# A change to a kernel

A Trainium2 kernel in raw Bass. Each change is traced through the code before it is run; then its result is given, and at the end why.

## The inputs

From the reference program:

~~~python
D_MODEL = 1024
BATCH = 1
SEQ = 1024
DEPTH = 1
D_MIX = 2 * D_MODEL
SSD_INNER = D_MIX // 2
SSD_HEAD_DIM = 64
SSD_HEADS = SSD_INNER // SSD_HEAD_DIM
SSD_GROUPS = 2
SSD_HEADS_PER_GROUP = SSD_HEADS // SSD_GROUPS
SSD_STATE = 128
CONV_WIDTH = 4
CONV_DIM = SSD_INNER + 2 * SSD_GROUPS * SSD_STATE
CHUNK = 128
POOL_WINDOWS = (2, 4, 8, 16)
POOL_WIDTH = D_MIX - SSD_INNER
POOL_GROUP_DIM = POOL_WIDTH // len(POOL_WINDOWS)
IN_PROJ_DIM = SSD_INNER + CONV_DIM + SSD_HEADS + POOL_WIDTH
MEM_LEN = 256
XATTN_HEADS = 4
XATTN_HEAD_DIM = D_MODEL // XATTN_HEADS
D_FF = int(math.ceil((8 * D_MODEL / 3) / 256) * 256)
EPS = 1e-6
DEPTH_2 = 2
GRID_W = 64
Q_BLOCK = 128
HEAD_DIM = 64
ROPE_THETA = 10000.0
A_HEADS = 8
A_KV_HEADS = 2
A_GROUPS = A_HEADS // A_KV_HEADS
A_Q = A_HEADS * HEAD_DIM
A_KV = A_KV_HEADS * HEAD_DIM
A_OUT = A_Q
B_HEADS = 8
B_NOPE = 64
B_ROPE = 32
B_V = 64
B_Q_LORA = 256
B_KV_LORA = 128
B_OUT = B_HEADS * B_V
C_HEADS = 16
C_KV_HEADS = 4
WINDOW = 128
def setup_inputs(seed=0):
    out = dict(first_inputs(seed))
    for name, value in second_inputs(seed + 1).items():
        if name != "x":
            out[name + "_2"] = value
    return out
def setup_inputs(seed=0):
    import zlib
    import numpy as np
    out = dict(_drawn_inputs(seed))
    spreads = {}
    factors = {'mix_norm': 2.966,
     'conv_b': 3.408,
     'd_skip': 8.0,
     'ssd_norm': 5.334,
     'pool_scale': 5.722,
     'xattn_norm': 8.0,
     'mem_norm': 8.0,
     'ffn_norm': 5.015,
     'final_norm': 2.715,
     'norm_w_2': 8.0,
     'ada_b_2': 4.521,
     'a_q_norm_2': 8.0,
     'a_k_norm_2': 8.0,
     'b_q_lora_norm_2': 8.0,
     'b_kv_lora_norm_2': 8.0,
     'b_w_uq_2': 3.525,
     'b_w_uk_2': 3.68,
     'c_sink_2': 8.0,
     'final_norm_2': 2.834}
    for name, (base, spread) in spreads.items():
        noise = np.random.default_rng([zlib.crc32(name.encode()), seed]).standard_normal(out[name].shape)
        drawn = base * np.exp(spread * noise) if base else spread * noise
        out[name] = __import__('jax').numpy.asarray(drawn.astype(out[name].dtype))
    for name, factor in factors.items():
        out[name] = (out[name] * factor).astype(out[name].dtype)
    return out
~~~

## The kernel

This version passes the check below. Parts that the changes do not touch are left out, as marked.

~~~python
import numpy as np
import concourse.bass as bass
from concourse import mybir
from concourse.alu_op_type import AluOpType as ALU
ACT = mybir.ActivationFunctionType
F32 = mybir.dt.float32
F32R = mybir.dt.float32r
AX = mybir.AxisListType.X
S = 1024
D = 1024
EPS = 1e-6
FF = 2816
# ... lines 13 to 23 left out
    def up(self, key=None):
        self.n += self.by
        if key is not None:
            assert self.table.get(key, self.n) == self.n, key
            self.table[key] = self.n
        return self.sem, self.by
    def to(self, key):
        return self.sem, self.table.get(key, 1) if self.sem is None else self.table[key]
# ... lines 32 to 34 left out
    def wait_ge(self, sem, value):
        return self
    def then_inc(self, sem, by):
        return self
    def matmul(self, *a, **k):
        return self
# ... lines 41 to 54 left out
        self.w_hi, self.w_lo, self.mm, self.hi, self.lo = m["w_hi"], m["w_lo"], m["mm"], m["hi"], m["lo"]
# ... lines 56 to 65 left out
VECS = {}
# ... lines 67 to 86 left out
class Kernel:
    def __init__(self, dr, sb, ps):
        self.dr, self.sb, self.P, self.T = dr, sb, ps, sb["T"]
        self.H, self.XH, self.XL = sb["H"], sb["XH"], sb["XL"]
        self.AH, self.AL = sb["AH"], sb["AL"]
        self.order, self.no, self.end, self.count, self.tiles, self.ring = [], {}, {}, {}, {}, 0
# ... lines 93 to 95 left out
    def vec(self, name, i=0, rows=slice(0, 128)):
        a = VECS[name][0]
        return self.sb["vecs"][rows, a + i:a + i + 1]
# ... lines 99 to 118 left out
        self.no[name] = len(self.order)
# ... lines 120 to 122 left out
        dr = self.dr
# ... lines 124 to 182 left out
    def halves(self, i):
        kb, n = self.order[i].shape[1], self.order[i].shape[2]
        return (self.sb[w][i % 2][:, 0:kb * n].rearrange("p (k n) -> p k n", k=kb) for w in ("wh", "wl"))
# ... lines 186 to 208 left out
    def pe_place(self, e, slot):
        for count, key in self.emptied[slot]:
            e.wait_ge(*count.to(key))
# ... lines 212 to 217 left out
        e.matmul(out, wh, xh, start=first, stop=False)
        e.matmul(out, wh, xl, start=False, stop=False)
        return e.matmul(out, wl, xh, start=False, stop=last)
    def tile(self, stage, j, tokens=S):
        slot, m = self.tiles[stage, j]
        return self.P[slot][0:m, 0:tokens]
    def pe_first_pair(self, e, stage, xh, xl, ready, emptied, between):
        halves, slots = [], []
# ... lines 226 to 248 left out
    def pe_linear(self, e, stage, xh, xl, ready, emptied, tokens=S, width=128, between=None, paired=False,
# ... lines 250 to 253 left out
        for n in range(j, self.count[stage][0] if upto is None else upto):
            i = self.no[stage, n]
            wh, wl = self.halves(i)
# ... lines 257 to 259 left out
            for c0 in range(0, cols, width):
                slot, m = self.tiles[stage, j]
# ... lines 262 to 279 left out
    def pe_last_by_halves(self, e, stage, xh, xl, emptied, inside):
        n = self.count[stage][0] - 1
        i = self.no[stage, n]
        wh, wl = self.halves(i)
        kb, slot = self.order[i].shape[1], self.tiles[stage, n][0]
# ... lines 285 to 297 left out
    def pe_pair_by_halves(self, e, stage, name, emptied, inside, between=None):
        XH, XL = self.XH, self.XL
        halves = [tuple(self.halves(self.no[stage, j])) for j in range(2)]
# ... lines 301 to 303 left out
        for h, j, k in steps:
            ts = slice(512 * h, 512 * h + 512)
            if (h, k) == (0, 0):
                e.wait_ge(*self.s.w_hi.to(self.no[stage, j]))
                e.wait_ge(*self.s.w_lo.to(self.no[stage, j]))
# ... lines 309 to 311 left out
            wh, wl = halves[j]
# ... lines 313 to 320 left out
    def pe_linear_t(self, e, stage, xh, xl, blocks, emptied):
        for j in range(self.count[stage][0]):
            i = self.no[stage, j]
            wh, wl = self.halves(i)
            kb, n = self.order[i].shape[1], self.order[i].shape[2]
            slot = self.tiles[stage, j][0]
# ... lines 327 to 350 left out
    def act_square(self, e, name, i, src, scale=1.0):
        if i > 2:
            e.wait_ge(*self.s.dve.to((name, "sum", i - 2)))
        e.activation(self.T[i % 2 if i else 2], src, ACT.Square, scale=scale).then_inc(*self.s.act.up((name, "sq", i)))
    def dve_square(self, e, name, i):
        if i:
            e.wait_ge(*self.s.act.to((name, "sq", i)))
# ... lines 358 to 360 left out
    def pe_roots(self, e, name, sq, done, m=8, kb=1):
# ... lines 362 to 389 left out
    def dve_diagonal(self, e, name, v, diag, m):
        d = diag[:, 0:128 * m].rearrange("p (c l) -> p c l", l=128)
        e.wait_ge(*self.s.dve.here())
        e.tensor_tensor(d, self.con("ident").unsqueeze(1).to_broadcast([128, m, 128]),
                        v.unsqueeze(2).to_broadcast([128, m, 128]), ALU.mult).then_inc(*self.s.dve.up((name, "diag")))
    def pe_spread(self, e, name, diag, m=8):
# ... lines 396 to 400 left out
        ins.then_inc(*self.s.mm.up((name, "spread")))
        self.emptied[3] = [(self.s.act, (name, "r"))]
    def act_spread(self, e, name, r, m=8):
        e.wait_ge(*self.s.mm.to((name, "spread")))
        e.activation(r[:, 0:128 * m], self.P[3][:, 0:128 * m], ACT.Copy).then_inc(*self.s.act.up((name, "r")))
    def pe_rstd(self, e, name, sq, done, m=8, kb=1):
# ... lines 407 to 411 left out
    def dve_rstd(self, e, name, sq, n=D, m=8):
        self.dve_diagonal(e, name, self.dve_roots(e, name, m, 0, n), sq, m)
    def half_of(self, h):
        return slice(512 * h, 512 * h + 512)
# ... lines 416 to 429 left out
    def dve_half_diagonal(self, e, name, diag, h, eps=EPS):
# ... lines 431 to 443 left out
        e.tensor_tensor(diag[:, self.half_of(h)].rearrange("p (c l) -> p c l", l=128),
                        self.con("ident").unsqueeze(1).to_broadcast([128, 4, 128]),
                        v.unsqueeze(2).to_broadcast([128, 4, 128]), ALU.mult).then_inc(*self.s.dve.up((name, "diag", h)))
    def pe_half_spread(self, e, name, diag, h):
        e.wait_ge(*self.s.dve.to((name, "diag", h)))
        e.matmul(self.P[3][:, self.half_of(h)], self.con("ones"), diag[:, self.half_of(h)], start=True,
                 stop=True).then_inc(*self.s.mm.up((name, "spread", h)))
    def dve_half_scaled(self, e, norm, name, gain, h, k):
        if k == 0:
            e.wait_ge(*self.s.mm.to((norm, "spread", h)))
# ... lines 454 to 456 left out
        ts = self.half_of(h)
        e.scalar_tensor_tensor(out=self.T[k % 2][:, ts], in0=self.H[:, k, ts], scalar=gain(k), in1=self.P[3][:, ts],
                               op0=ALU.mult, op1=ALU.mult).then_inc(*self.s.dve.up((name, k) if h else (name, k, 0)))
    def act_half_shifted(self, e, name, layer, h, k):
        ts = self.half_of(h)
        e.wait_ge(*self.s.dve.to((name, k) if h else (name, k, 0)))
        e.activation(self.XH[:, k, ts], self.T[k % 2][:, ts], ACT.Identity,
                     bias=self.mod(layer, 0, k)).then_inc(*self.s.hi.up((name, k) if h else (name, k, 0)))
    def dve_half_low(self, e, name, layer, h, k):
        ts, key = self.half_of(h), (name, k) if h else (name, k, 0)
        e.wait_ge(*self.s.hi.to(key))
        e.scalar_tensor_tensor(out=self.XL[:, k, ts], in0=self.T[k % 2][:, ts], scalar=self.mod(layer, 0, k),
                               in1=self.XH[:, k, ts].bitcast(F32), op0=ALU.add,
# ... lines 470 to 476 left out
    def act_start(self, e):
# ... lines 478 to 482 left out
        for k in range(8):
            e.wait_ge(*self.s.h[k].to("x"))
            e.activation(self.sb["RAWH"][:, k, :], self.H[:, k, :], ACT.Copy,
                         scale=self.vec("mix_norm", k)).then_inc(*self.s.hi.up(("raw", k)))
            self.act_square(e, "n0", k, self.H[:, k, :])
    def dve_start(self, e):
# ... lines 489 to 492 left out
        for k in range(8):
            e.wait_ge(*self.s.hi.to(("raw", k)))
            e.scalar_tensor_tensor(out=self.sb["RAWL"][:, k, :], in0=self.H[:, k, :], scalar=self.vec("mix_norm", k),
# ... lines 496 to 508 left out
    def act_z0(self, e):
        def empty(e, j):
# ... lines 511 to 516 left out
            for k in {1: range(4), 2: range(4, 8)}.get(j, ()):
                e.wait_ge(*self.s.dve.to(("x1", k)))
                e.activation(self.XH[:, k, :], self.T[(2, 0, 1)[k % 3]], ACT.Copy).then_inc(*self.s.hi.up(("x1", k)))
# ... lines 520 to 522 left out
    def dve_z0(self, e):
# ... lines 524 to 529 left out
        def low(e, k):
            e.wait_ge(*self.s.hi.to(("x1", k)))
            e.tensor_tensor(self.XL[:, k, :], self.T[(2, 0, 1)[k % 3]], self.XH[:, k, :].bitcast(F32),
                            ALU.subtract).then_inc(*self.s.lo.up(("x1", k)))
        def empty(e, j):
# ... lines 535 to 537 left out
            for k in blocks:
# ... lines 539 to 542 left out
                e.scalar_tensor_tensor(out=self.T[(2, 0, 1)[k % 3]], in0=self.H[:, k, :],
                                       scalar=self.vec("mix_norm", k), in1=self.T[3], op0=ALU.mult,
# ... lines 545 to 553 left out
    def pe_pool(self, e):
        sb = self.sb
        def v(g):
            self.pe_linear(e, ("v", g), self.XH, self.XL, self.x1_ready, lambda j: [(self.s.act, ("v", g, j))])
# ... lines 558 to 573 left out
    def act_pool(self, e):
# ... lines 575 to 589 left out
        def mix(g):
            def empty(e, j):
# ... lines 592 to 594 left out
                e.activation(sb["pool_y"][:, :], self.tile(("mix", g), j), ACT.Copy,
                             scale=self.vec("pool_scale", 2 * g + j)).then_inc(*self.s.act.up(("py", g, j)))
# ... lines 597 to 666 left out
    def pe_z1(self, e):
        self.pe_linear(e, "z1", self.XH, self.XL, self.x1_ready, lambda j: [(self.s.act, ("z", 5 + j))])
# ... lines 669 to 689 left out
    def pe_conv(self, e):
        self.pe_linear(e, "dt", self.XH, self.XL, self.x1_ready, lambda j: [(self.s.act, "dt")])
        between = {3: self.pe_mem_norm, 10: self.pe_dt_tokens}
        self.pe_linear(e, "conv", self.XH, self.XL, self.x1_ready, lambda n: [(self.s.act, ("ct", n))], between=between)
        self.pe_linear(e, "z2", self.XH, self.XL, self.x1_ready, lambda j: [(self.s.act, ("z", 6 + j))])
    def act_conv(self, e):
        sb = self.sb
        e.wait_ge(*self.s.dve.to("conv"))
        def dt(e, j):
            e.wait_ge(*self.s.mm.to(("dt", 0)))
            e.activation(sb["DT"][:, :], self.tile("dt", 0), ACT.Identity,
                         bias=self.vec("dt_bias", rows=slice(0, 16))).then_inc(*self.s.act.up("dt"))
        def end(e, n):
            j = 8 + n if n < 4 else n - 4
            e.wait_ge(*self.s.dve.to(("ca", n)))
            if j < 8:
                e.activation(sb["XS"][:, j, :], sb["conv_a"][:, :], ACT.Silu,
                             bias=self.vec("conv_b", j)).then_inc(*self.s.act.up(("xs", j)))
            else:
                e.activation(sb["BC"][:, j - 8, :], sb["conv_a"][:, :], ACT.Silu,
                             bias=self.vec("conv_b", j)).then_inc(*self.s.act.up(("bc", j - 8)))
# ... lines 711 to 724 left out
        def gate(e, j):
# ... lines 726 to 732 left out
            self.act_weights(e, self.no["so", j])
        for j in range(2):
            gate(e, j)
    def dve_conv(self, e):
# ... lines 737 to 741 left out
        def empty(e, n):
# ... lines 743 to 746 left out
            e.tensor_scalar(CA, c[:, 0:1024], self.vec("conv_w", 4 * j), None, ALU.mult).then_inc(*self.s.dve.up())
            for i in range(1, 4):
                e.wait_ge(*self.s.dve.here())
                e.scalar_tensor_tensor(out=CA, in0=c[:, i:1024 + i], scalar=self.vec("conv_w", 4 * j + i), in1=CA,
# ... lines 751 to 757 left out
    def sp_conv(self, e):
        self.sp_weights(e, self.no["conv", 4])
# ... lines 760 to 763 left out
        self.sp_weights(e, self.no["conv", 7])
        e.wait_ge(*self.s.act.to("mem"))
        e.dma_start(self.dr["mT"], self.sb["ME0"][:, :, :]).then_inc(*self.s.me.up("out"))
        self.sp_weights(e, self.no["z2", 0])
        e.wait_ge(*self.s.dt.to("rows"))
        self.sp_rows(e, 0)
        self.sp_weights(e, self.no["so", 0])
# ... lines 771 to 774 left out
        self.sp_weights(e, self.no["so", 2])
# ... lines 776 to 784 left out
    def act_mem_norm(self, e):
        self.act_rstd(e, "nm", self.sb["MR"][:, :], m=2)
        e.wait_ge(*self.s.dve.to("mem"))
        for k in range(8):
            x = self.sb["ME0"][:, k, :]
            e.activation(x, x, ACT.Copy, scale=self.vec("mem_norm", k)).then_inc(*self.s.act.up("mem" if k == 7 else None))
    def dve_mem_norm(self, e):
# ... lines 792 to 794 left out
        e.tensor_tensor(ME, ME, self.sb["MR"][:, :].unsqueeze(1).to_broadcast([128, 8, 256]),
                        ALU.mult).then_inc(*self.s.dve.up("mem"))
    def act_softplus(self, e):
        q1, q2, q3, _ = self.sb["dtq"]
# ... lines 799 to 804 left out
    def dve_softplus(self, e):
        q1, q2, _, _ = self.sb["dtq"]
# ... lines 807 to 812 left out
    def dve_dt_log(self, e):
        _, q2, _, q4 = self.sb["dtq"]
# ... lines 815 to 832 left out
    def act_dt_end(self, e):
        e.activation(self.sb["A1"][:, :], self.vec("a_log", rows=slice(0, 16)), ACT.Exp).then_inc(*self.s.act.up("a"))
# ... lines 835 to 862 left out
    def dve_dt_diagonals(self, e):
        dd = self.sb["dtq"][3][:, 0:128].rearrange("h (c g) -> h c g", c=8)
        e.wait_ge(*self.s.act.to("dec"))
        e.tensor_tensor(dd, self.sb["CD"][:, :].unsqueeze(2).to_broadcast([16, 8, 16]),
                        self.sb["consts"][0:16, 0:16].unsqueeze(1).to_broadcast([16, 8, 16]),
                        ALU.mult).then_inc(*self.s.dve.up("dd"))
    def pe_dt_tokens(self, e):
        p3 = self.P[3]
        self.pe_place(e, 3)
# ... lines 872 to 892 left out
    def tok(self, i, c):
        t = self.sb["TOK"][:, :].rearrange("p (i c h) -> p i c h", i=3, c=8)
        return t[:, i, c, :].unsqueeze(2).to_broadcast([128, 16, 64])
# ... lines 896 to 921 left out
    def pe_ssd(self, e):
        sb, s = self.sb, self.s
        pt, pb, pm, py = self.P
        BC, XS = sb["BC"], sb["XS"]
        e.wait_ge(*s.act.to(("xs", 7)))
        self.pe_place(e, 0)
        for c in range(-1, 8):
            n = c + 1
            cs, ns, u = slice(128 * c, 128 * c + 128), slice(128 * n, 128 * n + 128), c % 2
            if n < 8:
# ... lines 932 to 941 left out
                else:
                    self.pe_place(e, 1)
# ... lines 944 to 957 left out
            if c >= 0:
                if c:
                    e.wait_ge(*(s.dve if c > 1 else s.act).to(("y", c - 1)))
                else:
                    self.pe_place(e, 3)
# ... lines 963 to 970 left out
            if 0 <= c < 7:
# ... lines 972 to 975 left out
                else:
                    self.pe_place(e, 2)
# ... lines 978 to 1012 left out
    def pool_ssd(self, e):
        sb, s = self.sb, self.s
        a = VECS["d_skip"][0]
        skip = sb["vecs"][:, a:a + 8].unsqueeze(2).to_broadcast([128, 8, 128])
# ... lines 1017 to 1023 left out
        for n in range(8):
            if 1 < n:
                cd = sb["CDB"][:, :].rearrange("p (c h) -> p c h", c=7)[:, n - 1, :].unsqueeze(2)
                e.wait_ge(*s.dve.to(("st", n - 2)))
                e.tensor_tensor(self.hd(sb["STM"][:, :]), self.hd(sb["ST"][:, :]), cd.to_broadcast([128, 16, 64]),
# ... lines 1029 to 1042 left out
    def dve_ssd(self, e):
        sb, s = self.sb, self.s
        pt, pb, pm, py = self.P
        XS, ST = sb["XS"], sb["ST"][:, :]
        def weigh(n, g):
            x = self.rows_of(n)[:, 8 * g:8 * g + 8, :]
            cb = pb[:, 768 + 128 * g:896 + 128 * g].unsqueeze(1).to_broadcast([128, 8, 128])
# ... lines 1050 to 1063 left out
        for c in range(-1, 8):
            n, YT = c + 1, self.T[2 + c % 2]
            if n < 8:
# ... lines 1067 to 1075 left out
                e.tensor_tensor(pb[:, 768:1024].rearrange("p (g l) -> p g l", g=2),
                                pb[:, 512:768].rearrange("p (g l) -> p g l", g=2),
                                self.con("causal").unsqueeze(1).to_broadcast([128, 2, 128]),
# ... lines 1079 to 1106 left out
    def sp_ssd_out(self, e):
        self.sp_weights(e, self.no[("q", 1), 0] + 1)
    def pe_ssd_out(self, e):
# ... lines 1110 to 1113 left out
        self.pe_linear(e, "so", self.XH, self.XL, None, emptied, between=between, start=2)
    def act_ssd_out(self, e):
# ... lines 1116 to 1118 left out
        for h in range(2):
            ts = self.half_of(h)
# ... lines 1121 to 1123 left out
            for j in range(8):
                e.activation(self.XH[:, j, ts], XS[:, j, ts], ACT.Copy,
                             scale=self.vec("ssd_norm", j)).then_inc(*self.s.hi.up(("o", j) if h else ("o", j, 0)))
        for j in range(8):
            self.act_square(e, "n1", j, XS[:, j, :])
        def empty(e, j):
            for i in {0: (), 1: (), 2: (0, 1, 2)}.get(j, (j,)):
# ... lines 1131 to 1133 left out
                e.activation(self.AH[:, i, :], self.H[:, i, :], ACT.Copy,
                             scale=self.vec("xattn_norm", i)).then_inc(*self.s.hi.up(("x2", i)))
# ... lines 1136 to 1138 left out
    def dve_scaled_low(self, e, name, lo, src, gain, hi):
        e.wait_ge(*self.s.hi.to(name))
        e.scalar_tensor_tensor(out=lo, in0=src, scalar=gain, in1=hi.bitcast(F32), op0=ALU.mult,
                               op1=ALU.subtract).then_inc(*self.s.lo.up(name))
    def dve_out_low(self, e, h, j):
        ts = self.half_of(h)
        self.dve_scaled_low(e, ("o", j) if h else ("o", j, 0), self.XL[:, j, ts], self.sb["XS"][:, j, ts],
                            self.vec("ssd_norm", j), self.XH[:, j, ts])
    def dve_ssd_out(self, e):
# ... lines 1148 to 1154 left out
        def empty(e, j):
            for i in {0: (), 1: (), 2: (0, 1, 2)}.get(j, (j,)):
# ... lines 1157 to 1164 left out
                self.dve_scaled_low(e, ("x2", i), self.AL[:, i, :], self.H[:, i, :], self.vec("xattn_norm", i),
# ... lines 1166 to 1168 left out
    def sp_memory(self, e):
# ... lines 1170 to 1173 left out
        self.sp_weights(e, self.no["wo", 0] + 2)
# ... lines 1175 to 1178 left out
        self.sp_weights(e, self.no[("gu", 0), 0] + 2)
    def pe_memory(self, e):
# ... lines 1181 to 1183 left out
        for stage in MEMORY:
            kind, j = stage[0:2]
            if kind == "q":
                ready = (lambda k: []) if j else (lambda k: [(s.hi, ("x2", k)), (s.lo, ("x2", k))])
                self.pe_linear(e, stage, self.AH, self.AL, ready, lambda _, j=j: [(s.dve, ("q", j))],
                               between=stage in between and {0: between[stage]})
            elif kind == "xk":
                ready = (lambda k: []) if j else (lambda k: [(s.hi, ("m", k // 2)), (s.lo, ("m", k // 2))])
                self.pe_linear(e, stage, sb["MMH"], sb["MML"], ready, lambda _, j=j: [(s.lo, ("xk", j))], tokens=256)
            else:
                self.pe_memory_values(e, stage)
    def pe_memory_values(self, e, stage):
        _, c, i = stage
        n = self.no[stage]
        wh, wl = self.halves(n)
        e.wait_ge(*self.s.w_hi.to(n))
        e.wait_ge(*self.s.w_lo.to(n))
        if i == 0:
            self.pe_place(e, 3)
        for b in range(2):
            ts = slice(128 * b, 128 * b + 128)
            for k in range(2):
                mh, ml = self.sb["MMH"][:, 2 * i + k, ts], self.sb["MML"][:, 2 * i + k, ts]
                ins = self.three(e, self.P[3][:, 512 * b:512 * b + 512], mh, ml, wh[:, k, :], wl[:, k, :],
# ... lines 1208 to 1212 left out
    def act_memory(self, e):
        sb, s = self.sb, self.s
        def query(j):
            e.wait_ge(*s.dve.to(("q", j)))
            e.wait_ge(*s.lo.to(("m", 3)))
            e.activation(self.XH[:, j, :], self.T[j == 1], ACT.Copy).then_inc(*s.hi.up(("q", j)))
# ... lines 1219 to 1223 left out
        def value(stage):
            self.act_weights(e, self.no[stage] + 2)
            _, c, i = stage
# ... lines 1227 to 1242 left out
        for stage in MEMORY:
            kind, j = stage[0:2]
            if kind == "q":
                empty = lambda e, _, js={0: (), 1: (0, 1)}.get(j, (j,)): [query(i) for i in js]
                self.act_tiles(e, stage, empty, stage in between and {0: between[stage]})
            elif kind == "xk":
                self.act_tiles(e, stage, lambda e, _, j=j: key(j))
# ... lines 1250 to 1255 left out
    def dve_memory(self, e):
# ... lines 1257 to 1265 left out
        def query_low(j):
            self.dve_low(e, ("q", j), self.XL[:, j, :], self.T[j == 1], self.XH[:, j, :])
# ... lines 1268 to 1276 left out
        for stage in MEMORY:
            kind, j = stage[0:2]
            if kind == "q":
                self.dve_tiles(e, stage, lambda e, _, j=j: queries(j),
                               {0: lambda e: self.dve_rstd(e, "n2", self.T[2])} if j == 0 else None)
            elif kind == "xk":
                empty = lambda e, _, j=j: self.dve_low(e, ("xk", j), sb["KTL"][:, j, :], self.tile(("xk", j), 0, 256),
                                                       sb["KTH"][:, j, :])
                self.dve_tiles(e, stage, empty)
            else:
                self.dve_weights(e, self.no[stage] + 2)
# ... lines 1288 to 1292 left out
    def pe_xattn(self, e):
        sb, s, P = self.sb, self.s, self.P
        XH, XL, KTH, KTL = self.XH, self.XL, sb["KTH"], sb["KTL"]
        def turn(n):
# ... lines 1297 to 1300 left out
            else:
                self.pe_place(e, 2)
# ... lines 1303 to 1308 left out
        def scores(n):
# ... lines 1310 to 1315 left out
            else:
                self.pe_place(e, n)
            for q in range(2):
                qs = slice(256 * i + 128 * q, 256 * i + 128 * q + 128)
                for m, (a, c) in enumerate(((XH, KTH), (XL, KTH), (XH, KTL))):
# ... lines 1321 to 1324 left out
        def values(n):
# ... lines 1326 to 1329 left out
            for d in range(2):
# ... lines 1331 to 1333 left out
                else:
                    self.pe_place(e, 3)
# ... lines 1336 to 1353 left out
    def act_xattn(self, e):
        sb, s = self.sb, self.s
        for n in range(20):
# ... lines 1357 to 1371 left out
            if n >= 4:
                h, i = (n - 4) // 4, n % 4
                qs = slice(256 * i, 256 * i + 256)
                for d in range(2):
                    e.wait_ge(*s.mm.to(("xval", n - 4, d)))
                    e.activation(self.XH[:, 2 * h + d, qs], self.P[3][:, 512 * d:512 * d + 256],
# ... lines 1378 to 1386 left out
    def dve_xattn(self, e):
        sb, s = self.sb, self.s
        for n in range(20):
# ... lines 1390 to 1401 left out
            if n >= 4:
                h, i = (n - 4) // 4, n % 4
                qs = slice(256 * i, 256 * i + 256)
                for d in range(2):
                    self.dve_low(e, ("xo", n - 4, d), self.XL[:, 2 * h + d, qs], self.P[3][:, 512 * d:512 * d + 256],
                                 self.XH[:, 2 * h + d, qs])
    def pe_xattn_out(self, e):
# ... lines 1409 to 1412 left out
        self.pe_linear(e, "wo", self.XH, self.XL, ready, lambda j: [(s.dve, ("h2", j))])
    def act_xattn_out(self, e):
        def empty(e, j):
            e.wait_ge(*self.s.dve.to(("h2", j)))
            self.act_square(e, "n3", j, self.H[:, j, :])
            e.activation(self.AH[:, j, :], self.H[:, j, :], ACT.Copy,
                         scale=self.vec("ffn_norm", j)).then_inc(*self.s.hi.up(("x3", j)))
        self.act_tiles(e, "wo", empty)
    def dve_xattn_out(self, e):
        def empty(e, j):
# ... lines 1423 to 1427 left out
            self.dve_scaled_low(e, ("x3", j), self.AL[:, j, :], self.H[:, j, :], self.vec("ffn_norm", j),
# ... lines 1429 to 1462 left out
    def pe_ada_sum(self, e, i):
        self.pe_place(e, 3)
# ... lines 1465 to 1470 left out
    def dve_ada_sum(self, e, i):
        layer, part, a = i // 3, i % 3, 8 * i
        MOD = self.sb["MOD"][:, a:a + 8]
        bias, gain, last = ((VECS[n][0], VECS[n][0] + m) for n, m in (("ada_b_2", 48), ("norm_w_2", 16), ("final_norm", 8)))
# ... lines 1475 to 1478 left out
        if part == 1:
            e.wait_ge(*self.s.dve.here())
            e.scalar_tensor_tensor(out=MOD, in0=MOD, scalar=1.0, in1=vecs[:, gain[0] + 8 * layer:gain[0] + 8 * layer + 8],
# ... lines 1482 to 1486 left out
    def sp_ffn(self, e):
        for stage, j, _, _ in self.ffn_tiles():
            if (stage, j) in self.last_of:
                self.sp_weights(e, self.last_of[stage, j] + 4)
        self.sp_weights(e, self.no["va", 0] + 1)
# ... lines 1492 to 1497 left out
    def pe_ffn(self, e):
        s, sb = self.s, self.sb
        sums = {(stage, j): i for stage, j, _, i in self.ffn_tiles() if i is not None}
# ... lines 1501 to 1518 left out
        s, T, a = self.s, self.T, VECS["c_2"][0]
# ... lines 1520 to 1548 left out
    def dve_ffn(self, e):
        s, T, sb = self.s, self.T, self.sb
        plan = {(stage, j): (step, i) for stage, j, step, i in self.ffn_tiles()}
        def between(stage):
            out = {j: (lambda e, i=i: self.dve_ada_sum(e, i)) for (a, j), (_, i) in plan.items()
# ... lines 1554 to 1588 left out
        def last(e, j):
# ... lines 1590 to 1596 left out
            else:
                e.wait_ge(*s.act.to(("n4", "sq", 0)))
# ... lines 1599 to 1614 left out
    def pe_first_roots(self, e):
        slot = self.tiles["va", 0][0]
        self.pe_place(e, slot)
        e.wait_ge(*self.s.dve.to(("n4", "sum", 7)))
        for c in range(8):
            ins = e.matmul(self.P[slot][:, c:c + 1], self.T[2][:, 128 * c:128 * c + 128], self.con("ones")[:, 0:1],
                           start=True, stop=True)
        ins.then_inc(*self.s.mm.up(("n4", "roots")))
        self.emptied[slot] = [(self.s.dve, "both")]
    def act_two_norms(self, e):
        s = self.s
        def square(h):
            ts = self.half_of(h)
# ... lines 1628 to 1630 left out
            e.activation(self.T[1][:, ts], self.H[:, 7, ts], ACT.Square).then_inc(*s.act.up(("n4", "sq", 7, h)))
# ... lines 1632 to 1634 left out
        self.act_weights(e, self.no["lq", 0])
# ... lines 1636 to 1640 left out
        self.act_weights(e, self.no["lq", 1])
# ... lines 1642 to 1648 left out
    def dve_two_norms(self, e):
        s, T, ACC2 = self.s, self.T, self.sb["ACC2"][:, :]
        def add(j, h=0):
# ... lines 1652 to 1656 left out
            ts = self.half_of(h)
# ... lines 1658 to 1660 left out
        def both_sum(h):
            ts = self.half_of(h)
            e.wait_ge(*s.act.to(("n4", "sq", 7, h)))
# ... lines 1664 to 1666 left out
        def first_sum(h):
            ts = self.half_of(h)
# ... lines 1669 to 1685 left out
        self.dve_weights(e, self.no["lq", 0])
# ... lines 1687 to 1693 left out
        self.dve_weights(e, self.no["lq", 1])
# ... lines 1695 to 1706 left out
        e.tensor_copy(self.sb["RS"][:, 32:40], self.P[self.tiles["va", 0][0]][:, 0:8]).then_inc(*s.dve.up("both"))
# ... lines 1708 to 1714 left out
    def act_shifted(self, e, name, layer):
        for k in range(8):
            e.wait_ge(*self.s.dve.to((name, k)))
            e.activation(self.XH[:, k, :], self.T[k % 2], ACT.Identity,
                         bias=self.mod(layer, 0, k)).then_inc(*self.s.hi.up((name, k)))
    def dve_shifted(self, e, name, gain, layer, done):
        e.wait_ge(*done)
        for k in range(9):
            if k < 8:
                if k > 1:
                    e.wait_ge(*self.s.lo.to((name, k - 2)))
                e.scalar_tensor_tensor(out=self.T[k % 2], in0=self.H[:, k, :], scalar=gain(k), in1=self.T[3],
                                       op0=ALU.mult, op1=ALU.mult).then_inc(*self.s.dve.up((name, k)))
            if k:
                e.wait_ge(*self.s.hi.to((name, k - 1)))
                e.scalar_tensor_tensor(out=self.XL[:, k - 1, :], in0=self.T[(k - 1) % 2],
                                       scalar=self.mod(layer, 0, k - 1), in1=self.XH[:, k - 1, :].bitcast(F32),
# ... lines 1732 to 1734 left out
    def sp_even(self, e):
        e.wait_ge(*self.s.mm.to((("dn", LAST), 0)))
        e.dma_start(self.sb["AXIAL"][:, :, :], self.dr["axial"]).then_inc(*self.s.ax.up("in"))
        self.sp_weights(e, self.no[("g", 0), 0] + 1)
        self.sp_spill(e, "spill2", lambda j: [(self.s.dve, ("x0", j))])
        self.sp_weights(e, self.no["rv", 0] + 2)
# ... lines 1741 to 1745 left out
    def dve_first_norm(self, e):
        e.wait_ge(*self.s.act.to(("d1", "r")))
        for k in range(8):
            e.scalar_tensor_tensor(out=self.H[:, k, :], in0=self.H[:, k, :], scalar=self.vec("final_norm", k),
# ... lines 1750 to 1754 left out
    def act_latent(self, e, name, j):
        n, gain, at, _, _ = self.latent(name)
        e.wait_ge(*self.s.mm.to((name, j)))
        e.activation(self.sb["QSF"][at + j][:, :], self.tile(name, j), ACT.Copy,
                     scale=self.vec(gain, j)).then_inc(*self.s.act.up((name, j)))
    def act_latent_squares(self, e, name):
        e.wait_ge(*self.s.mm.to(("d1" if name == "lq" else "lq", "spread")))
        for j in range(self.latent(name)[0]):
            self.act_square(e, name, j, self.tile(name, j))
    def pe_latent_roots(self, e, name):
        n = self.latent(name)[0]
        self.pe_roots(e, name, self.T[2], self.s.dve.to((name, "sum", 1)) if n > 1 else self.s.act.to((name, "sq", 0)))
        self.emptied[3] = [(self.s.dve, (name, "diag"))]
    def act_latent_end(self, e, name):
        n, _, at, hi, _ = self.latent(name)
# ... lines 1770 to 1779 left out
    def dve_latent_end(self, e, name):
        n, _, at, hi, lo = self.latent(name)
# ... lines 1782 to 1787 left out
    def pe_turn_values(self, e):
        e.wait_ge(*self.s.act.to("va"))
        self.pe_place(e, 3)
# ... lines 1791 to 1801 left out
    def act_rotary(self, e, name):
        p = self.tile(name, 0)
        before = "va" if name == ("ka",) else ((("qa", name[1] - 1) if name[1] else ("ka",)), 1)
# ... lines 1805 to 1808 left out
        e.activation(self.T[0], p, ACT.Copy, scale=self.vec("a_q_norm_2" if name[0] == "qa" else "a_k_norm_2")).then_inc(
            *self.s.act.up((name, "x")))
        e.activation(self.T[1], p, ACT.Square).then_inc(*self.s.act.up((name, "sq")))
    def pe_rotary(self, e, name):
        e.wait_ge(*self.s.act.to((name, "sq")))
        for slot, w, z in ((3, "rot", self.T[0]), (2, "heads", self.T[1])):
            self.pe_place(e, slot)
            for t in (0, 512):
                ins = e.matmul(self.P[slot][:, t:t + 512], self.con(w), z[:, t:t + 512], start=True, stop=True)
# ... lines 1818 to 1822 left out
        e.activation(SQ, self.P[2], ACT.Ln, bias=self.con("eps"), scale=1.0 / 64).then_inc(*self.s.act.up())
# ... lines 1824 to 1871 left out
    def pe_even(self, e):
        s = self.s
        def linear(stage, emptied, behind=None):
            self.pe_linear(e, stage, self.XH, self.XL, self.x4_ready, emptied, between=behind and {0: behind})
        self.pe_pair_by_halves(e, "lq", "x4", lambda j: [(s.act, ("lq", "sq", j))], {
# ... lines 1877 to 1882 left out
        linear("ck", lambda j: [(s.act, ("ck", "sq", 0))], lambda e: self.pe_spread(e, "lq", self.T[2]))
        for stage in EVEN:
            task = self.BEHIND.get(stage)
            emptied = lambda j, stage=stage: [(s.act, (stage, "out") if stage[0] in ("g", "kr") else (stage, "sq"))]
# ... lines 1887 to 1895 left out
        s, T = self.s, self.T
# ... lines 1897 to 2017 left out
    def pe_attention(self, e):
# ... lines 2019 to 2023 left out
        def turned(n):
            for d in range(2):
                if n:
                    e.wait_ge(*s.lo.to(("pt", n - 1, d)))
                elif d == 0:
                    self.pe_place(e, 2)
# ... lines 2030 to 2034 left out
        def scores(n):
# ... lines 2036 to 2038 left out
            else:
                self.pe_place(e, n)
# ... lines 2041 to 2064 left out
        def slab(name, g):
            i = self.no[name, g]
            e.wait_ge(*s.w_lo.to(i))
            return [w[:, 0] for w in self.halves(i)]
        def beside(n, job):
# ... lines 2070 to 2073 left out
            if kind == "rope":
                g, j, t = job[1:]
                wh, wl = slab("rv", g)
                ts = slice(512 * t, 512 * t + 512)
                for k in range(2):
                    c = slice(256 * k + 128 * j, 256 * k + 128 * j + 128)
                    ins = self.three(e, o, wh[:, c], wl[:, c], self.sb["CQH"][:, k, ts], self.sb["CQL"][:, k, ts],
# ... lines 2081 to 2083 left out
            elif kind == "v":
                g, part = job[1:]
                wh, wl = slab("rv", g)
                for k in range(2):
                    ts = slice(256 * part + 128 * k, 256 * part + 128 * k + 128)
                    ins = self.three(e, o[:, 256 * k:256 * k + 256], self.sb["CKH"][:, 0, ts], self.sb["CKL"][:, 0, ts],
                                     wh[:, 512:768], wl[:, 512:768], True, True)
                ins.then_inc(*s.mm.up(("bank", "v", g, part)))
                free[u] = [(s.lo, job)]
            elif kind == "q":
                h, t = job[1:]
                wh, wl = slab("qk", h // 4)
                ts = slice(512 * t, 512 * t + 512)
                for k in range(2):
                    c = slice(256 * k + 64 * (h % 4), 256 * k + 64 * (h % 4) + 64)
                    ins = self.three(e, o[0:64, :], wh[:, c], wl[:, c], self.sb["CQH"][:, k, ts],
# ... lines 2100 to 2102 left out
            elif kind == "k":
                h, t = job[1:]
                wh, wl = slab("qk", h // 4)
                c, ts = slice(512 + 64 * (h % 4), 576 + 64 * (h % 4)), slice(512 * t, 512 * t + 512)
                ins = self.three(e, o[0:64, :], wh[:, c], wl[:, c], self.sb["CKH"][:, 0, ts], self.sb["CKL"][:, 0, ts],
# ... lines 2108 to 2127 left out
    def act_attention(self, e):
# ... lines 2129 to 2167 left out
        for n in range(134):
# ... lines 2169 to 2186 left out
            for i, position in self.WEIGHTS.items():
                if position == n:
                    self.act_weights(e, self.no[i])
# ... lines 2190 to 2197 left out
    def dve_attention(self, e):
# ... lines 2199 to 2255 left out
        for n in range(134):
# ... lines 2257 to 2279 left out
            for i, position in self.WEIGHTS.items():
                if position == n:
                    self.dve_weights(e, self.no[i])
    def pool_attention(self, e):
        s = self.s
        for n in range(128):
            r = self.sb["WST"][n % 4][:, 2:3].to_broadcast([128, 512])
# ... lines 2287 to 2295 left out
    def sp_attention(self, e):
# ... lines 2297 to 2299 left out
        self.sp_weights(e, self.no["qk", 1] + 1)
        for h in range(8):
# ... lines 2302 to 2307 left out
            if h == 0:
                self.sp_weights(e, self.no["eo", 0] + 1)
            elif h == 3:
                self.sp_weights(e, self.no["eo", 1] + 1)
# ... lines 2312 to 2317 left out
    def sp_even_out(self, e):
# ... lines 2319 to 2321 left out
        self.sp_weights(e, self.no["vo", 0] + 3)
# ... lines 2323 to 2329 left out
    def act_even_out(self, e):
# ... lines 2331 to 2345 left out
        self.act_weights(e, self.no["eo", 7] + 2)
# ... lines 2347 to 2353 left out
    def act_half_square(self, e, norm, name, h):
        ts = self.half_of(h)
# ... lines 2356 to 2358 left out
        e.activation(self.T[1][:, ts], self.H[:, 7, ts], ACT.Square).then_inc(*self.s.act.up((norm, "sq", 7, h)))
    def dve_even_out(self, e):
# ... lines 2361 to 2377 left out
        self.dve_weights(e, self.no["eo", 7] + 2)
# ... lines 2379 to 2393 left out
    def dve_half_gated(self, e, stage, layer, name, back, h):
        ts = self.half_of(h)
        H = self.H[:, 7, ts]
# ... lines 2397 to 2401 left out
    def dve_half_sum(self, e, norm, h):
        ts = self.half_of(h)
        e.wait_ge(*self.s.act.to((norm, "sq", 7, h)))
# ... lines 2405 to 2409 left out
        H = self.H[:, j, :]
# ... lines 2411 to 2415 left out
    def sp_odd(self, e):
        self.sp_spill(e, "spill3", lambda j: [(self.s.dve, ("h5", j))])
        self.sp_weights(e, self.no["oo", 0] + 2)
# ... lines 2419 to 2425 left out
    def pe_odd(self, e):
# ... lines 2427 to 2432 left out
        self.pe_linear(e, "ko", self.XH, self.XL, ready, lambda j: [(s.act, ("ko", j))])
        self.pe_linear(e, "qo", self.XH, self.XL, ready, lambda j: [(s.act, ("qo", j))])
        self.pe_linear(e, "go", self.XH, self.XL, ready, lambda j: [(s.act, ("go", j))])
        for j in range(2):
            self.pe_place(e, 2 + j)
# ... lines 2438 to 2443 left out
        s, T, sb = self.s, self.T, self.sb
# ... lines 2445 to 2495 left out
        s, T, sb = self.s, self.T, self.sb
# ... lines 2497 to 2519 left out
    def w_scores(self, n):
        k0, k1, _ = self.keys_of(n % 8)
        return self.P[n % 2].rearrange("p (q k) -> p q k", q=2)[:, :, 0:128 * (k1 - k0) + 2]
    def w_probs(self, n):
        k0, k1, _ = self.keys_of(n % 8)
        at = 0 if n % 8 == 0 else 2
        return self.sb["WS"][n % 3][:, :, at:at + 128 * (k1 - k0)]
    def w_turned(self, n, q):
        k0, k1, _ = self.keys_of(n % 8)
        m = k1 - k0
        return self.P[2][:, 512 * q:512 * q + 128 * m].rearrange("p (k l) -> p k l", k=m)
    def w_halves(self, name, n, q):
        k0, k1, _ = self.keys_of(n % 8)
# ... lines 2533 to 2537 left out
    def sp_windowed(self, e):
# ... lines 2539 to 2550 left out
        for j in range(4, 8):
            e.wait_ge(*s.lo.to(("oo", j - 4)))
            e.dma_start(self.T[j % 4], self.dr["gT"][:, j, :]).then_inc(*s.gl[j].up("end"))
    def pe_windowed(self, e):
        s, sb, P = self.s, self.sb, self.P
        def turn(n):
            x = self.w_probs(n)
            m = x.shape[2] // 128
            for q in range(2):
# ... lines 2560 to 2562 left out
                elif q == 0:
                    self.pe_place(e, 2)
# ... lines 2565 to 2567 left out
        def scores(n):
# ... lines 2569 to 2574 left out
            else:
                self.pe_place(e, n)
# ... lines 2577 to 2589 left out
        def values(n):
            k0, k1, _ = self.keys_of(n % 8)
# ... lines 2592 to 2596 left out
            else:
                self.pe_place(e, 3)
# ... lines 2599 to 2685 left out
            if n < 56 and n % 8 in (5, 6):
                bias(n // 8 + 1, n % 8 - 5)
    def pool_windowed(self, e):
        s = self.s
        def sink(hp):
            f, c = self.sb["BF"][hp % 2], VECS["c_sink_2"][0] + 2 * hp
            e.wait_ge(*s.b[hp % 2].to(hp))
            for k in (0, 386):
                e.tensor_tensor(f[:, :, k:k + 1], f[:, :, k:k + 1], self.sb["vecs"][:, c:c + 2].unsqueeze(2),
                                ALU.add).then_inc(*s.pool.up(("sink", hp) if k else None))
        sink(0)
        for n in range(64):
            x = self.w_probs(n)
            e.wait_ge(*s.act.to(("wexp", n)))
            e.wait_ge(*s.dve.to(("winv", n)))
            for q in range(2):
                r = self.sb["WST"][n % 4][:, 4 + q:5 + q].to_broadcast([128, x.shape[2]])
                e.tensor_tensor(x[:, q, :], x[:, q, :], r, ALU.mult).then_inc(*s.pool.up(("wsc", n, q)))
            if n < 56 and n % 8 == 2:
                sink(n // 8 + 1)
    def pe_odd_out(self, e):
        s = self.s
        self.pe_linear(e, "oo", self.XH, self.XL, lambda k: [(s.lo, ("oo", k))], lambda j: [(s.dve, ("h6", j))],
                       paired=True, upto=7)
# ... lines 2710 to 2717 stand in the diff
            e.wait_ge(*s.dve.to(("o2", j)))
            e.activation(self.XH[:, j, :], self.T[j % 4], ACT.Copy).then_inc(*s.hi.up(("oo", j)))
        def empty(e, j):
            e.wait_ge(*s.dve.to(("h6", j)))
            self.act_square(e, "n6", j, self.H[:, j, :])
        self.act_tiles(e, "oo", empty, upto=7)
# ... lines 2724 to 2729 stand in the diff
        def gate(j):
            e.wait_ge(*s.gl[j].to("end"))
            e.tensor_tensor(T[j % 4], self.sb["O2"][j][:, :], T[j % 4], ALU.mult).then_inc(*s.dve.up(("o2", j)))
        gate(0)
        for j in range(8):
            if j < 7:
                gate(j + 1)
            self.dve_low(e, ("oo", j), self.XL[:, j, :], T[j % 4], self.XH[:, j, :])
# ... lines 2738 to 2744 stand in the diff
                                   op0=ALU.mult, op1=ALU.mult).then_inc(*s.dve.up(("y", "out", h, k)))
        self.dve_half_gated(e, "oo", 1, "h6", "back3", 0)
        self.dve_half_sum(e, "n6", 0)
        self.dve_half_diagonal(e, "n6", T[2], 0)
        y(0, 0)
# ... lines 2750 to 2769 stand in the diff
        self.sp_conv(e)
        self.sp_ssd(e)
        self.sp_ssd_out(e)
        self.sp_memory(e)
        self.sp_ffn(e)
        self.sp_even(e)
        self.sp_attention(e)
        self.sp_even_out(e)
        self.sp_odd(e)
        self.sp_windowed(e)
        self.sp_odd_out(e)
    def scalar(self, e):
        self.act_start(e)
        self.act_z0(e)
        self.act_pool(e)
        self.act_z1(e)
        self.act_conv(e)
        self.act_ssd(e)
        self.act_ssd_out(e)
        self.act_memory(e)
        self.act_xattn(e)
        self.act_xattn_out(e)
        self.act_ffn(e)
        self.act_two_norms(e)
        self.act_even(e)
        self.act_attention(e)
        self.act_even_out(e)
        self.act_odd(e)
        self.act_windowed(e)
        self.act_odd_out(e)
    def vector(self, e):
        self.dve_start(e)
        self.dve_z0(e)
        self.dve_pool(e)
        self.dve_z1(e)
        self.dve_conv(e)
        self.dve_ssd(e)
        self.dve_ssd_out(e)
        self.dve_memory(e)
        self.dve_xattn(e)
        self.dve_xattn_out(e)
        self.dve_ffn(e)
        self.dve_two_norms(e)
        self.dve_even(e)
        self.dve_attention(e)
        self.dve_even_out(e)
        self.dve_odd(e)
        self.dve_windowed(e)
        self.dve_odd_out(e)
    def gpsimd(self, e):
        self.pool_ssd(e)
# ... lines 2821 to 2826 stand in the diff
        self.pe_z0(e)
        self.pe_pool(e)
        self.pe_z1(e)
        self.pe_conv(e)
        self.pe_ssd(e)
        self.pe_ssd_out(e)
        self.pe_memory(e)
        self.pe_xattn(e)
        self.pe_xattn_out(e)
        self.pe_ffn(e)
        self.pe_two_norms(e)
        self.pe_even(e)
        self.pe_attention(e)
        self.pe_even_out(e)
        self.pe_odd(e)
        self.pe_windowed(e)
        self.pe_odd_out(e)
def places(nc):
    K = 1024
    size = {"H": 32 * K, "X": 64 * K, "A": 64 * K, "W": 24 * K, "T": 16896, "C": 7520}
    at, o = {}, 16512
    for name, n in size.items():
        at[name] = o
        o += n
    fill = {name: 0 for name in size}
# ... lines 2852 to 2860 left out
    sb["XH"] = put("XH", "X", 0, [128, 8, S], F32R)
    sb["XL"] = put("XL", "X", 32 * K, [128, 8, S], F32R)
    sb["wf"] = [put(f"wf{i}", "W", 4 * K * i, [128, 1024], F32) for i in range(2)]
    sb["wh"] = [put(f"wh{i}", "W", 8 * K + 8 * K * i, [128, 1024], F32R) for i in range(2)]
# ... lines 2865 to 2949 left out
def program(nc, dram):
    dr = dict(dram)
    fold = lambda ap: ap.rearrange("(k p) t -> p k t", p=128)
    for name in ("xT", "memT", "yT"):
        dr[name] = fold(dram[name])
    for name in ("w_in", "w_out_mix", "w_q", "w_kv", "w_o", "w_gate_up", "w_down"):
        dr[name] = dram[name][0]
    for name in ("even_w_in", "even_w_out", "odd_w_in", "odd_w_out"):
        dr[name] = dram[name + "_2"][0]
# ... lines 2959 to 2961 left out
        dr[name] = [dram[name][g] for g in range(2)]
# ... lines 2963 to 2986 left out
def lay_vecs(x):
    parts = {}
    for name in ("mix_norm", "ssd_norm", "pool_scale", "xattn_norm", "mem_norm", "ffn_norm", "final_norm", "conv_b",
                 "c_2", "norm_w_2", "ada_b_2", "b_q_lora_norm_2", "b_kv_lora_norm_2", "final_norm_2"):
# ... lines 2991 to 3048 left out
def kernel(**inputs):
# ... lines 3050 to 3053 left out
    dram = {n: nc.dram_tensor(n, a.shape, F32, kind="ExternalInput").ap() for n, a in arrays.items()}
    dram["yT"] = nc.dram_tensor("yT", [D, S], F32, kind="ExternalOutput").ap()
    program(nc, dram)
    r = run_bass_kernel_spmd(nc, [arrays], core_ids=[0])
    return np.ascontiguousarray(r.results[0]["yT"].T)[None]
~~~

## The check

Each version is built for the chip and then run in the instruction-level simulator with its race detector on. The run must end, and the outputs must be finite and agree with the reference within bounds. A version can fail by a data race, a semaphore race, a deadlock, NaN or inf, wrong values, a read of memory that it has not written, or a refusal by the build. The simulator fills memory that was never written with NaN and refuses most reads of bytes that still belong to an earlier tile.

## Change 1, to the kernel above

~~~diff
--- before.py
+++ after.py
@@ -2710,8 +2710,16 @@
         self.pe_last_by_halves(e, "oo", self.XH, self.XL, lambda j: [(s.dve, ("h6", j))], {
             2: lambda e: self.pe_half_roots(e, "n6", self.T[2], 0),
             5: lambda e: self.pe_half_spread(e, "n6", self.T[2], 0)})
+        self.pe_repeat(e, 8)
         self.pe_half_roots(e, "n6", self.T[2], 1)
+        self.pe_repeat(e, 8)
         self.pe_half_spread(e, "n6", self.T[2], 1)
+    def pe_repeat(self, e, n):
+        wh, _ = self.halves(self.no["oo", 7])
+        slot = self.tiles["oo", 6][0]
+        self.pe_place(e, slot)
+        for _ in range(n):
+            e.matmul(self.P[slot][:, 0:512], wh[:, 0, :], self.XH[:, 0, 0:512], start=True, stop=True)
     def act_odd_out(self, e):
         s = self.s
         for j in range(8):
@@ -2724,6 +2732,22 @@
         for h in range(2):
             self.act_half_square(e, "n6", "h6", h)
             self.act_half_root(e, "n6", h)
+        e.wait_ge(*s.mm.to(("n6", "spread", 1)))
+        e.activation(self.T[3][:, 0:512], self.P[3][:, 512:1024], ACT.Copy).then_inc(*s.act.up("spread"))
+    SHARED = (0, 1, 2)
+    def pool_odd_out(self, e):
+        s = self.s
+        ts = self.half_of(1)
+        for k in self.SHARED:
+            H = self.H[:, k, ts]
+            e.wait_ge(*s.act.to(("n6", "sq", k)))
+            e.tensor_tensor(H, H, self.vec("final_norm_2", k).to_broadcast([128, 512]),
+                            ALU.mult).then_inc(*s.pool.up(("gain", k)))
+        e.wait_ge(*s.act.to("spread"))
+        for k in self.SHARED:
+            H = self.H[:, k, ts]
+            e.wait_ge(*s.pool.to(("gain", k)))
+            e.tensor_tensor(H, H, self.T[3][:, 0:512], ALU.mult).then_inc(*s.pool.up(("y", "out", 1, k)))
     def dve_odd_out(self, e):
         s, T = self.s, self.T
         e.wait_ge(*s.dve.to(("wo", 31)))
@@ -2738,7 +2762,7 @@
         self.dve_tiles(e, "oo", lambda e, j: self.dve_gated_sum(e, "oo", j, 1, "h6", "back3", "n6"), upto=7)
         def y(h, k):
             H = self.H[:, k, self.half_of(h)]
-            if k == 0:
+            if k == (self.SHARED[-1] + 1 if h else 0):
                 e.wait_ge(*s.mm.to(("n6", "spread", h)))
                 e.wait_ge(*s.dve.to(("n6", "sum", 7, h)))
             e.scalar_tensor_tensor(out=H, in0=H, scalar=self.vec("final_norm_2", k), in1=self.P[3][:, self.half_of(h)],
@@ -2750,20 +2774,20 @@
         self.dve_half_gated(e, "oo", 1, "h6", "back3", 1)
         y(0, 1)
         self.dve_half_sum(e, "n6", 1)
-        for k in range(2, 5):
+        for k in range(2, 4):
             y(0, k)
         self.dve_half_diagonal(e, "n6", T[2], 1)
-        for k in range(5, 8):
+        for k in range(4, 8):
             y(0, k)
         for k in range(8):
-            y(1, k)
+            if k not in self.SHARED:
+                y(1, k)
     def sp_odd_out(self, e):
         self.sp_weights(e, len(self.order))
-        for h in range(2):
-            for k in range(8):
-                e.wait_ge(*self.s.dve.to(("y", "out", h, k)))
-                e.dma_start(self.dr["yT"][:, k, self.half_of(h)], self.H[:, k, self.half_of(h)]).then_inc(*self.s.out.up((h, k)))
-        e.wait_ge(*self.s.out.to((1, 7)))
+        for h, k in [(0, k) for k in range(8)] + [(1, k) for k in (3, 4, 0, 5, 1, 6, 7, 2)]:
+            e.wait_ge(*(self.s.pool if h and k in self.SHARED else self.s.dve).to(("y", "out", h, k)))
+            e.dma_start(self.dr["yT"][:, k, self.half_of(h)], self.H[:, k, self.half_of(h)]).then_inc(*self.s.out.up((h, k)))
+        e.wait_ge(*self.s.out.to((1, 2)))
     def sync(self, e):
         self.loaded = 0
         self.sp_start(e)
@@ -2821,6 +2845,7 @@
         self.pool_ffn(e)
         self.pool_attention(e)
         self.pool_windowed(e)
+        self.pool_odd_out(e)
     def tensor(self, e):
         self.emptied = {0: [], 1: [], 2: [], 3: []}
         self.pe_start(e)
~~~

### Trace

1. Hunks in order.
 - `pe_odd_out`: two `pe_repeat(e, 8)` calls, one before and one after `pe_half_roots(..., 1)`. The new `pe_repeat` touches `P[slot][:, 0:512]` for the slot of `("oo", 6)`, the `wh` half of `("oo", 7)` and `XH[:, 0, 0:512]`; it has no increment.
 - `act_odd_out`: waits `("n6","spread",1)`, copies `P[3][:, 512:1024]` into `T[3][:, 0:512]`, increments act as `"spread"`.
 - `pool_odd_out`: new; multiplies `H[:, k, 512:1024]` in place for k = 0, 1, 2, by gain and then by `T[3]`.
 - `dve_odd_out`: the h = 1 wait moves to k = 3; the split is 2..3, then the diagonal, then 4..7; k = 0, 1, 2 are skipped for h = 1.
 - `sp_odd_out`: new store order, pool or dve waits, final wait `(1, 2)`.
 - `gpsimd`: calls the new function last.

2. `pe_repeat` operands. `wh` is `[128, 1024]` F32R seen as `p (k n)`; a 128-wide tile over 8 blocks makes `wh[:, 0, :]` 128 by 128. The moving side is 128 by 512 F32R, the output 512 fp32, which is one 2 KiB bank. Each matmul starts and stops its own group, so trip 0, trip 4 and trip 7 overwrite the same bytes. Legal as printed.

3. Are the inputs written and still stable? `XH[:, 0, :]` is written under `hi ("oo", 0)`. DVE's low part waits for that, and PE waits for `lo ("oo", k)` in `pe_linear`, so PE is behind both. No printed line writes XH after `hi ("oo", 7)`. The weights of `("oo", 7)` were used by `pe_last_by_halves` just before, and the name is the last tile of the last printed stage; `sp_weights(e, len(self.order))` only finishes the list. No later weight overwrites that buffer on the printed lines.

4. Does the repeat overwrite something a reader still needs? `pe_place(e, slot)` waits on `emptied[slot]`, set for tile 6 as `(s.dve, ("h6", 6))`, the DVE read of that tile. ACT's `empty` squares `H`, not PSUM. `pe_last_by_halves` uses tile 7's own slot. The spread lies in `P[3]`; ring slots appear to be 0 to 2, since `pe_ada_sum`, `pe_memory_values` and `pe_spread` use slot 3 between tiles. The ring assignment and the output bank of `pe_half_roots` are left out. If the roots of half 1 shared tile 6's bank, the second repeat would race with their reader; no printed line shows that they do.

5. Does a missing increment break a wait? The mm count rises only at `up`, and the repeats call none, so `("n6","spread",1)` keeps its value. Nothing reads the repeat's result.

6. ACT's copy. Producer: `pe_half_spread` writes `P[3][:, 512:1024]` and increments `("n6","spread",1)`; the copy waits for exactly that. Destination `T[3]`: earlier users are `gate(3)`, `gate(7)`, the `gT` loads, ACT's hi copy and DVE's low for j = 7. PE passed `lo ("oo", 7)` before its last tile, hence before the spread, and that low followed the hi copy. The sum and diagonal are in `T[2]`, where the square of block 0 also goes, the other squares in `T[0]` and `T[1]`. The internals of `dve_gated_sum` are left out, but they precede `diag 1` on DVE, which the spread waited for.

7. Is the bank read by two engines? DVE's `y(1, 3)` waits for the same spread and reads `P[3][:, 512:1024]`; ACT reads the same bank, and no semaphore orders those two reads. The Trainium skill's PSUM page says even ScalarE-read with VectorE-read on one bank and quadrant collides if simultaneous. So this is a real hazard on silicon. It is not a data conflict: both only read.

8. Can they meet in time? DVE's order after `diag 1` is y(0,4), y(0,5), y(0,6), y(0,7), then y(1,3). Each y handles 512 fp32 with a PSUM operand, 1× on DVE: about (120 + 512)/0.96, some 660 ns, so roughly 2.6 us. On the other side, PE needs one 512-column spread after the diagonal, perhaps with a remainder of the eight repeats ahead of it, and ACT's copy takes about (172 + 512)/1.2, 570 ns. The copy very probably ends before y(1,3) begins. During the copy DVE reads columns 0:512 of `P[3]`, the other bank. A timing-based conflict check should find nothing; a check that demands an ordering of two reads would object.

9. Pool's first pass. k = 0: waits act `("n6","sq",0)`, then writes `H[:, 0, 512:1024]`. The square read all of `H[:, 0, :]` after `("h6", 0)`, so DVE's write and ACT's read are both ordered before. DVE's sums use the squares in `T`. k = 1 and k = 2 are alike. The h = 0 y's and their stores touch columns 0:512 only. No printed later reader needs the unscaled half.

10. Pool's second pass. It waits for act `"spread"`, then for `("gain", k)`, then reads `T[3]`. All operands are SBUF fp32, so Pool's lack of PSUM access is respected. The `[128, 1]` vector broadcast matches `pool_windowed`'s form. The increments `("gain",0..2)` and `("y","out",1,0..2)` are distinct. Whether the bare act key `"spread"` occurs elsewhere is left out; printed keys are tuples or other words.

11. DVE loop, h = 1: k = 0, 1, 2 skipped; k = 3 is first and `SHARED[-1] + 1 = 3`, so both waits fire there. h = 0 still waits at k = 0. Each block is scaled once: DVE does gain times spread together, Pool does them in two products. y(0,2), y(0,3), then 4..7 covers half 0 whole. The earlier diagonal still has its own waits.

12. Stores: eight for h = 0, then 3, 4, 0, 5, 1, 6, 7, 2. The dve keys come in rising order 3, 4, 5, 6, 7; pool's in 0, 1, 2. Each store waits for its writer. `(1, 2)` is the last `up`, so its value is the total of 16 stores and the last wait covers them all. No cycle: PE, DVE, ACT, Pool and SP only wait backwards along that chain.

13. Weighing. Nothing certain was found. The riskiest new access is ACT's copy of `P[3][:, 512:1024]` beside `y(1, 3)`: its data is closed by the wait on `("n6","spread",1)`, its bank only by the four y(0,k) placed in front. Next is the hidden bank of the roots against the repeat. A pass is the likelier forecast, with a bank conflict as the main alternative.

Verdict before the run: it passes the check (chance of passing: 70 in 100).

### Result

The version failed with a data race.

~~~text
PsumBankConflict: PSUM bank conflict (core 0): DVE READ(P3) and the earlier Activation READ(P3) both use PSUM bank 7, partitions 0-31, and nothing orders them: the earlier instruction is Activation instruction #1746 and engine DVE is only synchronized with Activation instructions through #1745.
Prior Instruction I-5167 : ACT Activation wait:S[s_mm]>=1186 out=[dt.float32@T3_61_set:[[1024, 128], [1, 512]]] in=[dt.float32@P3_set+512:[[1024, 128], [1, 512]], 0, 1, 0] func=ActivationFunctionType.Copy  update:S[s_act]++1
Current Instruction I-10149 : DVE TensorScalarPtr wait:S[s_dve]>=1337 out=[dt.float32@H_49_set+3584:[[8192, 128], [1, 512]]] in=[dt.float32@H_49_set+3584:[[8192, 128], [1, 512]], dt.float32@vecs_62_set+222:[[227, 128], [1, 1]], dt.float32@P3_set+512:[[1024, 128], [1, 512]]] op0=AluOpType.mult reverse0=False op1=AluOpType.mult reverse1=False apply_transpose=False is_tensor_scalar_addr=False is_scalar_tensor_tensor=True is_tensor_tensor_scan=False negate_second_output=False  update:S[s_dve]++1
~~~

## Trying a fix

Step 7 found this fault. Activation #1746 (I-5167) is the copy into `T[3]`; DVE I-10149 is `y(1, 3)`. Both read bank 7, and DVE has synchronized only through #1745. A DVE wait for act `"spread"` before `y(1, 3)` supplies the order and also covers the later h = 1 reads.

~~~diff
--- before.py
+++ after.py
@@ -2764,4 +2764,6 @@
             H = self.H[:, k, self.half_of(h)]
             if k == (self.SHARED[-1] + 1 if h else 0):
+                if h:
+                    e.wait_ge(*s.act.to("spread"))
                 e.wait_ge(*s.mm.to(("n6", "spread", h)))
                 e.wait_ge(*s.dve.to(("n6", "sum", 7, h)))
~~~

The copy now completes before `y(1, 3)` reads bank 7, and y(1,4) to y(1,7) follow on DVE. No cycle arises: the copy waits only for the spread, whose diagonal precedes this wait on DVE. Counts are unchanged. A second fault could remain in Pool's products or the reordered stores, which the first error may have hidden; the traced waits cover them, so a pass is likely. Chance of passing: 90 in 100.

The patched version passed the check.

The pass confirms that DVE's wait for act `"spread"` orders the copy before `y(1, 3)`, and that the check finds no second fault in the Pool products, the stores or the repeats as they stand together; the patched version was not run on a chip. The patch cures the fault. It gives up any overlap of `y(1, 3)` to `y(1, 7)` with the copy, and the rest of the change stays.

## Why change 1 failed

The deciding rule comes from the message ("nothing orders them") and from the Trainium skill's PSUM page, which counts reads against reads: two engines' accesses to one bank and quadrant need an order between them. Before the change `act_odd_out` had no such copy, and DVE alone read the spread, behind its wait for PE.

A chip is exposed whenever the two reads overlap: the page reports an error status and wrong data for such reads. DVE has four h = 0 products queued ahead, so overlap may be rare in time, but nothing forbids it; how often it would happen on a chip is not shown here.

The trace in hindsight. Step 7 found the fault: "no semaphore orders those two reads". Step 8 then let it go with "A timing-based conflict check should find nothing", leaning without evidence on a detector that compares times, although it added that a check demanding an order would object. The message shows that the detector tests order. Step 13's "Nothing certain was found" is false, since step 7 had already found the unordered pair. Its "its bank only by the four y(0,k) placed in front" treats an estimated duration as a closing line, which it is not.

Step 7's "It is not a data conflict: both only read" is also too mild, since the PSUM page says colliding reads mostly return wrong data.

To carry over. When a change gives a second engine an access, be it only a read, to a PSUM bank and 32-partition quadrant that another engine also accesses, look for a wait, or a chain of waits, that puts one access after the other; a common wait on the producer, or an estimate of their timing, does not order them.
